# A change to a kernel

A Trainium2 kernel in raw Bass. Each change is traced through the code before it is run; then its result is given, and at the end why.

## The inputs

From the reference program:

~~~python
D_MODEL = 1024
BATCH = 1
SEQ = 256
DEPTH = 2
MIX_WIDTH = D_MODEL
A_HEADS = 8
A_HEAD_DIM = 64
IDX_HEADS = 8
IDX_DIM = 64
TOPK_MAX = 256
Q_BLOCK = 128
B_HEADS = 4
B_KEY_DIM = 64
B_VAL_DIM = 128
GATE_RANK = 16
GATE_TAU = 16.0
CHUNK = 64
D_FF = 2816
N_EXPERTS = 8
TOP_K_EXPERTS = 2
MOE_BLOCK = 256
N_DENSE = (DEPTH + 1) // 2
N_MOE = DEPTH // 2
DN_ALPHA = (2 * DEPTH) ** 0.25
DN_BETA = (8 * DEPTH) ** -0.25
NORM_EPS = 1e-5
A_Q_W = A_HEADS * A_HEAD_DIM
A_K_W = A_HEAD_DIM
A_V_W = A_HEAD_DIM
I_Q_W = IDX_HEADS * IDX_DIM
I_K_W = IDX_DIM
I_W_W = IDX_HEADS
B_Q_W = B_HEADS * B_KEY_DIM
B_K_W = B_HEADS * B_KEY_DIM
B_V_W = B_HEADS * B_VAL_DIM
B_G_W = B_HEADS * B_VAL_DIM
B_A_W = GATE_RANK
SEG_WIDTHS = (A_Q_W, A_K_W, A_V_W, I_Q_W, I_K_W, I_W_W, B_Q_W, B_K_W, B_V_W, B_G_W, B_A_W)
VALUE_SEGS = (2, 8)
PROJ_WIDTH = A_Q_W + A_K_W + A_V_W + I_Q_W + I_K_W + I_W_W + B_Q_W + B_K_W + B_V_W + B_G_W + B_A_W
kernel_name = 'hybrid_dsa_gla_deepnorm_moe'
def setup_inputs(seed: int = 0) -> dict:
    key = jax.random.key(seed)
    ks = jax.random.split(key, 20)
    f32 = jnp.float32
    nrm = lambda k, shape: jax.random.normal(k, shape, f32)
    col_scale = jnp.concatenate([
        jnp.full((w,), DN_BETA if i in VALUE_SEGS else 1.0, f32) for i, w in enumerate(SEG_WIDTHS)])
    return {
        'x': nrm(ks[0], (BATCH, SEQ, D_MODEL)),
        'c': nrm(ks[1], (BATCH, D_MODEL)),
        'w_in': nrm(ks[2], (DEPTH, D_MODEL, PROJ_WIDTH)) * (D_MODEL ** -0.5) * col_scale,
        'w_a2': nrm(ks[3], (DEPTH, GATE_RANK, B_HEADS * B_KEY_DIM)) * (GATE_RANK ** -0.5),
        'b_a': 0.1 * nrm(ks[4], (DEPTH, B_HEADS * B_KEY_DIM)),
        'gla_norm_g': 1.0 + 0.1 * nrm(ks[5], (DEPTH, B_VAL_DIM)),
        'w_out': nrm(ks[6], (DEPTH, MIX_WIDTH, D_MODEL)) * (MIX_WIDTH ** -0.5) * DN_BETA,
        'w_mod': nrm(ks[7], (DEPTH, D_MODEL, 6 * D_MODEL)) * (D_MODEL ** -0.5) * 0.1,
        'b_mod': 0.01 * nrm(ks[8], (DEPTH, 6 * D_MODEL)),
        'ln_g': 1.0 + 0.1 * nrm(ks[9], (DEPTH, 2, D_MODEL)),
        'ln_b': 0.02 * nrm(ks[10], (DEPTH, 2, D_MODEL)),
        'ffn_w_gate': nrm(ks[11], (N_DENSE, D_MODEL, D_FF)) * (D_MODEL ** -0.5),
        'ffn_w_up': nrm(ks[12], (N_DENSE, D_MODEL, D_FF)) * (D_MODEL ** -0.5),
        'ffn_w_down': nrm(ks[13], (N_DENSE, D_FF, D_MODEL)) * (D_FF ** -0.5) * DN_BETA,
        'w_router': nrm(ks[14], (N_MOE, D_MODEL, N_EXPERTS)) * (D_MODEL ** -0.5),
        'b_router': 0.01 * nrm(ks[15], (N_MOE, N_EXPERTS)),
        'moe_w_gate': nrm(ks[16], (N_MOE, N_EXPERTS, D_MODEL, D_FF)) * (D_MODEL ** -0.5),
        'moe_w_up': nrm(ks[17], (N_MOE, N_EXPERTS, D_MODEL, D_FF)) * (D_MODEL ** -0.5),
        'moe_w_down': nrm(ks[18], (N_MOE, N_EXPERTS, D_FF, D_MODEL)) * (D_FF ** -0.5) * DN_BETA,
    }
def setup_inputs(seed=0):
    import zlib
    import numpy as np
    out = dict(_drawn_inputs(seed))
    spreads = {}
    factors = {'b_a': 4.067, 'b_mod': 2.701, 'b_router': 21.744}
    for name, (base, spread) in spreads.items():
        noise = np.random.default_rng([zlib.crc32(name.encode()), seed]).standard_normal(out[name].shape)
        drawn = base * np.exp(spread * noise) if base else spread * noise
        out[name] = __import__('jax').numpy.asarray(drawn.astype(out[name].dtype))
    for name, factor in factors.items():
        out[name] = (out[name] * factor).astype(out[name].dtype)
    return out
~~~

## The kernel

This version passes the check below. Parts that the changes do not touch are left out, as marked.

~~~python
from contextlib import ExitStack
import concourse.bass as bass
from concourse import mybir
F32 = mybir.dt.float32
F32R = mybir.dt.float32r
I32 = mybir.dt.int32
ALU = mybir.AluOpType
ACT = mybir.ActivationFunctionType
AX = mybir.AxisListType
P = 128
D = 1024
KT = D // P
T = 256
TT = T // P
DEPTH = 2
# ... lines 16 to 20 left out
D_FF = 2816
FC = 256
STEPS = D_FF // FC
NE = 8
CHUNK_AT = (0, 1024, 2048)
CHUNK_W = (1024, 1024, 768)
TILES = (8, 8, 6)
HALF = [w // 4 for w in CHUNK_W]
WMAX = 1024
NRAW = 14
GROUPS = 3
SLOTS = GROUPS * 32
PASSES = -(-T // SLOTS)
GU_AT, DOWN_AT = (None, 0, 12, 24), (8, 20, 32)
# ... lines 35 to 40 stand in the diff
ALPHA = (2 * DEPTH) ** 0.25
EPS = 1e-5
NEG = -1.0e30
FILL = -1.0e38
TAKEN = -3.0e38
SQ = 64 ** -0.5
# ... lines 47 to 57 left out
KW = 200
MODS = [(0, 2), (0, 3), (0, 4), (1, 0), (1, 1), (1, 3), (1, 4), (0, 5), (1, 2), (1, 5)]
FIRST_MOD = 2
GATES = {2: 0, 9: 1, 10: 2, 11: 3}
MOD_ROWS = [(m + FIRST_MOD, l, a, k) for m, (l, a) in enumerate(MODS) for k in range(KT)]
ROWS_DENSE, ROWS_MIX1 = 24, 64
# ... lines 64 to 71 stand in the diff
ROW_BUF = (YC + YC + YC + HF + [YC0, X0 + 4, X0 + 2, X0 + 3] + HF + [X0 + i for i in range(8)] + HF
           + (HF + YC) * 10
           + YC + HF + [YC0, X0 + 6, X0 + 4, X0 + 5] + HF + [X0 + i for i in range(4)] + HF)
PT_BANK = (6, 7, 0, 1, 3, 0)
TOKEN_BANK = {1: ((1, 2), (4, 5)), 2: ((0, 1), (2, 3)), 3: ((1, 2), (0, 3))}
KT_ORDER = (4, 5, 6, 7, 0, 1, 2, 3)
YT_BANK, YT_PAIR = (6, 7, 0, 3), (2, 3, 0, 1)
HEAD_GROUPS = [(0, range(p, 8, 2), 128) for p in range(2)] + [(1, range(g + p, g + p + 4, 2), 256) for g in (0, 4) for p in range(2)]
NG = len(HEAD_GROUPS)
def hybrid_decoder(nc, x, c, w_in, w_a2, b_a, gla_norm_g, w_out, w_mod, b_mod, ln_g, ln_b,
# ... lines 82 to 84 left out
    with ctx:
        top = [16640]
        def place(name, shape, dt=F32, at=None):
            size = 4
            for n in shape[1:]:
                size *= n
            size = (size + 31) // 32 * 32
            if at is None:
                at = top[0]
                top[0] += size
            return nc.alloc_sbuf_tensor_at(name, shape, dt, offset=at)
# ... lines 96 to 99 left out
        hT_H = place("hT_H", [P, KT, T], F32R)
        hTL_at = top[0]
        hT_L = place("hT_L", [P, KT, T], F32R)
        hfull_at = top[0]
        hfull = place("hfull", [P, KT, T])
        ycat_at = top[0]
        ycat = place("ycat", [P, TT, D])
        rows_at = top[0]
        g_row = place("g_row", [P, D])
        lng_row = place("lng_row", [P, D])
        lnb_row = place("lnb_row", [P, D])
# ... lines 111 to 120 left out
        ident = place("ident", [P, P])
        slot_id = place("slot_id", [P, P])
        rev8 = place("rev8", [P, NE])
        half_neg = place("half_neg", [P, 8])
        stage_at = top[0]
        stage = place("stage", [P, P])
        stage2 = place("stage2", [P, P])
        ln_cols = place("ln_cols", [P, 64])
        cols = place("cols", [P, P])
        modT = place("modT", [P, DEPTH * 48])
# ... lines 131 to 136 stand in the diff
        rstd = place("rstd", [P, TT])
        shift_n = place("shift_n", [P, TT])
        iw = place("iw", [P, TT, 8])
        top8 = place("top8", [P, 8])
        nmax = place("nmax", [P, TT, A_HEADS])
# ... lines 142 to 147 left out
        wr = place("wr", [P, KT, NE])
        br_row = place("br_row", [P, NE])
# ... lines 150 to 153 left out
        over = top[0]
        raw_g1 = place("raw_g1", [P, KT, FC])
        raw_u1 = place("raw_u1", [P, KT, FC])
        raw_d0 = place("raw_d0", [P, 2, D])
        raw_d1 = place("raw_d1", [P, 2, D])
        d_H = place("d_H", [P, 2, D], F32R)
# ... lines 160 to 162 left out
        end = top[0]
# ... lines 164 to 199 left out
        assert top[0] <= end, (top[0] - end)
        assert end <= 229344, end
        pT1 = place("pT1", [P, 16, P], at=hfull_at)
        top[0] = end
        zeros = place("zeros", [P, 256])
        routed = place("routed", [P, 2, TT, NE])
# ... lines 206 to 209 left out
        rank_tab = place("rank_tab", [P, TT, PASSES * NE + 1])
        gate_tab = place("gate_tab", [P, TT, PASSES * NE + 1])
        rt = [place(f"rt{i}", [P, TT, NE]) for i in range(10)]
        v2 = place("v2", [P, 6, TT])
        tick = place("tick", [P, 8])
        npass_f = place("npass_f", [P, 4])
        npass_i = place("npass_i", [P, 2], I32)
        slots = nc.dram_tensor("slots", [ROWS, D], F32, kind="Internal").ap()
# ... lines 218 to 223 stand in the diff
        mod_row = [[place(f"mod_row{l}_{i}", [P, D], at=at) for i, at in enumerate(
            [hfull_at, hfull_at + 4096, ycat_at, ycat_at + 4096] + [over + (32 if l else 48) * 1024 + 4096 * j for j in range(4 if l else 8)]
            + [over + 56 * 1024, over + 60 * 1024, over + 64 * 1024] * l)]
            for l in range(DEPTH)]
        u_at = [over - 48 * 1024, over - 40 * 1024, over - 8 * 1024, hidT_at]
        uh_at = [over - 32 * 1024, over - 24 * 1024, over - 16 * 1024]
        u_raw = [place(f"u_raw{i}", [P, KT, UNITC], at=at) for i, at in enumerate(u_at)]
        u_low = [place(f"u_low{i}", [P, KT, UNITC], F32R, at=at) for i, at in enumerate(u_at)]
        u_high = [place(f"u_high{i}", [P, KT, UNITC], F32R, at=at) for i, at in enumerate(uh_at)]
        raw_at = [over + 8192 * i for i in (0, 1, 2, 3, 6, 7, 8, 9, -6, -5, -4, -3, -2, -1)]
        assert over + 80 * 1024 <= end
        raw_w = [place(f"raw_w{i}", [P, 2, WMAX], at=raw_at[i]) for i in range(NRAW)]
        one_P = place("one_P", [P, TT, 2, SLOTS], at=over + 40 * 1024)
        heT = [place(f"heT{i}", [P, GROUPS, 8, 32], at=hidT_at + 3072 * i) for i in range(2)]
        he = place("he", [P, GROUPS, 256], at=hidT_at + 8192)
        xg = place("xg", [P, 2, GROUPS, KT, 32], at=hTH_at)
        y_sum = place("y_sum", [P, D], at=hTL_at)
        x_rows = place("x_rows", [P, GROUPS, 256], at=hTL_at + 4096)
        last_G = place("last_G", [P, TT, GROUPS, P], at=rows_at)
        gate3_half = place("gate3_half", [P, 512], at=hfull_at + 6144)
        back = [[place(f"back{t}_{j}", [P, D], at=over + (32 + 8 * t + 4 * j) * 1024) for j in range(2)] for t in range(TT)]
        last_S = place("last_S", [P, GROUPS, T], at=hTH_at)
        y_last = place("y_last", [P, GROUPS, 512], at=hfull_at)
        score, dsel, prob, relu = [score0, score1], [dsel0, dsel1], [prob0, prob1], [relu_a, relu_b]
        xb = [place(f"xb{t}", [P, D], at=over + (32 + 4 * t) * 1024) for t in range(TT)]
        XB, XB_ORDER = ((4, 5), (6, 3)), ((0, 0), (1, 0), (1, 1), (0, 1))
# ... lines 250 to 256 stand in the diff
            f_guH f_guL f_gu f_silu f_hid f_t f_tH f_tL f_dH f_dL f_d
            rt_ps lg8 expd sel rank_ps npass lg_rd xb_ps xsplit G xg_ps xg
            zeroed row_to sent x_rows x_turned y_kept y_all row_back came
            m_used m_silu m_hid m_tH m_oS m_st m_S m_sc m_acc m_y0 m_y1 m_end""".split():
            s[name] = sem("s_" + name)
        row_ld = [sem(f"s_row_ld{i}") for i in range(NROWBUF)]
        mod_ld = row_ld + [sem(f"s_mod_ld{i}") for i in range(NROWBUF, len(FIRST_ROWS))]
# ... lines 264 to 307 left out
        def _(sp):
            for i, (a, k) in enumerate(FIRST_ROWS):
                sp.dma_start(mod_first[:, k, a * D:(a + 1) * D], w_mod[0, k * P:(k + 1) * P, a * D:(a + 1) * D]).then_inc(mod_ld[i], 16)
                if i == 0:
                    sp.dma_start(c_col[:], c.rearrange("a (j p) -> p (a j)", p=P), allow_slow_non_contiguous=True).then_inc(s["c_ld"], 16)
                if i in X_AFTER:
                    t = X_AFTER.index(i)
                    sp.dma_start(x_sb[:, t, :], x[0, t * P:(t + 1) * P, :]).then_inc(s["x_ld"], 16)
            def load_mod_rows(*rows):
                for n in rows:
# ... lines 318 to 320 left out
                    if before is not None:
                        sp.wait_ge(s["row_rd"], before + 1)
                    if n == 0:
                        sp.wait_ge(s["mod_ps"], 1)
# ... lines 325 to 334 left out
                    if n == ROWS_DENSE:
                        sp.wait_ge(s["hT_L"], 4)
                        sp.wait_ge(s["f_gu"], 2)
                        sp.wait_ge(s["x_ln"], 2)
                    if n == ROWS_MIX1:
                        sp.wait_ge(s["x_ln"], 4)
                    sp.dma_start(mod_row[mix][ROW_BUF[n]][:], w_mod[l, k * P:(k + 1) * P, a * D:(a + 1) * D])\
                        .then_inc(row_ld[ROW_BUF[n]], 16)
            def unit_load(l, u):
                if u >= 4:
                    sp.wait_ge(s["proj"], l * NU + u - 3)
                elif l:
                    if u < 2:
                        sp.wait_ge(s["f_guL"], 2 * (STEPS - 2))
                    elif u == 2:
                        sp.wait_ge(s["f_gu"], 2 * (STEPS - 1))
                    else:
                        sp.wait_ge(s["f_d"], 4 * STEPS)
# ... lines 353 to 362 left out
            def dense_gu(q):
# ... lines 364 to 367 left out
                elif q == 2:
                    sp.wait_ge(s["row_rd"], 22)
# ... lines 370 to 401 left out
            def load_down(e, pr, n, c):
                for a in (1, 0, *range(2, TILES[c] // 2)):
# ... lines 404 to 406 left out
                    first = CHUNK_AT[c] + a * 256
                    sp.dma_start(raw_w[i][:].rearrange("p j d -> p (j d)"),
                                 md[e, first:first + 256, :].rearrange("(p j) d -> p (j d)", j=2)).then_inc(m_ld[i], 16)
# ... lines 410 to 434 left out
            for t in range(TT):
                sp.wait_ge(s["x_ln"], 7 + t)
# ... lines 437 to 439 left out
        def _(pool):
            n = [0]
            def link(ins):
                n[0] += 1
                ins.then_inc(s["pool_chain"], 1)
                pool.wait_ge(s["pool_chain"], n[0])
            link(pool.memset(stage[:], 0.0))
            pool.dma_start(stage[0:96, :], b_mod.rearrange("l (j p) -> (l j) p", p=P)).then_inc(s["stage_ld"], 16)
            pool.dma_start(stage[104:108, :], b_a.rearrange("l (j p) -> (l j) p", p=P)).then_inc(s["stage_ld"], 16)
            pool.dma_start(wr[:], w_router[0].rearrange("(k p) e -> p k e", p=P)).then_inc(s["small_ld"], 16)
            pool.dma_start(br_row[:], b_router[0:1, :].broadcast_to([P, NE])).then_inc(s["small_ld"], 16)
            link(pool.memset(ident[:], 0.0))
            link(pool.affine_select(out=ident[:], in_=ident[:], compare_op=ALU.not_equal, fill=1.0, base=0,
# ... lines 453 to 458 left out
            link(pool.iota(dist[:], pattern=[[1, T]], base=-P, channel_multiplier=-1, allow_small_or_imprecise_dtypes=True))
            link(pool.affine_select(out=dist[:], in_=dist[:], compare_op=ALU.is_ge, fill=NEG, base=P,
                                    pattern=[[-1, T]], channel_multiplier=1))
            link(pool.memset(ahead[:], 0.0))
            link(pool.affine_select(out=ahead[:], in_=ahead[:], compare_op=ALU.is_ge, fill=FILL, base=P,
                                    pattern=[[-1, T]], channel_multiplier=1))
            pool.iota(slot_id[:], pattern=[[1, P]], base=0, channel_multiplier=0, allow_small_or_imprecise_dtypes=True)
            pool.iota(rev8[:], pattern=[[-1, NE]], base=NE, channel_multiplier=0, allow_small_or_imprecise_dtypes=True)
            pool.memset(half_neg[:], -0.5).then_inc(s["const"], 1)
            pool.memset(tick[:, 0:1], 0.0).then_inc(s["m_used"], FREE)
            pool.memset(tick[:, 1:2], 0.0).then_inc(s["x_turned"], 1)
            pool.memset(tick[:, 2:3], 0.0).then_inc(s["y_kept"], 16)
            link(pool.memset(zeros[:], 0.0))
            link(pool.memset(stage2[:], 0.0))
            pool.dma_start(stage2[0:32, :], ln_g.rearrange("l s (j p) -> (l s j) p", p=P)).then_inc(s["stage2_ld"], 16)
            pool.dma_start(stage2[32:64, :], ln_b.rearrange("l s (j p) -> (l s j) p", p=P)).then_inc(s["stage2_ld"], 16)
            def load_rows(ph):
                l, k = ph // 2, ph % 2
                pool.dma_start(lng_row[:], ln_g[l, k:k + 1, :].broadcast_to([P, D])).then_inc(s["rows_ld"], 16)
                pool.dma_start(lnb_row[:], ln_b[l, k:k + 1, :].broadcast_to([P, D])).then_inc(s["rows_ld"], 16)
            def norm_power(ph):
                for t in range(TT):
                    pool.wait_ge(s["mv"], ph * TT + t + 1)
                    link(pool.tensor_scalar(veps[:, t:t + 1], mv[:, t, 1:2], EPS, None, ALU.add))
                    rows = pool.tensor_tensor(rstd[:, t:t + 1], veps[:, t:t + 1], half_neg[:, 0:1], ALU.pow)
                    if ph < 3:
                        link(rows)
                        rows = pool.tensor_scalar(shift_n[:, t:t + 1], mv[:, t, 0:1], rstd[:, t:t + 1], -1.0, ALU.mult, ALU.mult)
# ... lines 487 to 494 stand in the diff
            def mixer(l):
                link(pool.memset(wa2[:], 0.0))
                for q in range(4):
                    pool.dma_start(wa2[BLK * q + RANK:BLK * (q + 1), :], w_a2[l]).then_inc(s["wa2_ld"], 16)
                pool.memset(qfP[:], 0.0)
                pool.memset(qxP[:], 0.0).then_inc(s["pads"], 1)
                if l:
# ... lines 502 to 510 stand in the diff
                    pool.tensor_tensor(rms[:, t, :], rms[:, t, :], half_neg[:, 4:8], ALU.pow).then_inc(s["rms"], 1)
            pool.wait_ge(s["mod_ps"], 1)
            gate_bias(0, 2, g_row)
            mixer(0)
            norm_power(0)
# ... lines 516 to 523 stand in the diff
            pool.wait_ge(s["mod_ps"], 10)
            gate_bias(1, 5, gate3_row)
            norm_power(2)
            pool.wait_ge(s["zeroed"], 16 * PASSES * NE)
            pool.wait_ge(s["xsplit"], 4)
            pool.wait_ge(s["row_to"], 1)
# ... lines 530 to 533 left out
            pool.wait_ge(s["x_ln"], 6)
# ... lines 535 to 544 left out
        def _(act):
            A = nc.scalar.activation
            n = [0]
            def link(ins):
                n[0] += 1
                ins.then_inc(s["act_chain"], 1)
# ... lines 551 to 556 stand in the diff
                    act.wait_ge(s["proj"], l * NU + u - 2)
                elif l:
                    act.wait_ge(s["f_gu"], 2 * (STEPS - 1))
                dst, src = u_high[(u - PLAIN) % 3], u_raw[u % 4]
                if u == U_KEYS:
                    A(dst[:, :, 0:P], src[:, :, 0:P], ACT.Copy).then_inc(s["wH"], 1)
                else:
                    A(dst[:], src[:], ACT.Copy).then_inc(s["wH"], 1)
            def evacuate(l, u):
# ... lines 566 to 568 left out
                if u in (U_IQ0, U_IQ1):
                    v = u - U_IQ0
                    last = A(iqT[:, 2 * v:2 * v + 2, :], two, ACT.Copy, scale=SQ)
                elif u in (U_AQ0, U_AQ1):
                    v = u - U_AQ0
                    last = A(aqT[:, 2 * v:2 * v + 2, :], two, ACT.Copy, scale=SQ)
                elif u == U_KEYS:
                    A(ikP[0:64, 0, :], b[64:128, 0:T], ACT.Copy)
                    A(ikP[64:128, 1, :], b[64:128, 0:T], ACT.Copy)
                    own = b[:, T:T + 144].rearrange("p (t h) -> p t h", t=2)
                    A(iw[:], own[:, :, 0:8], ACT.Copy, scale=8 ** -0.5).then_inc(s["ik"], 1)
# ... lines 580 to 595 left out
            def high_of_tokens(ph):
                for h in ((1, 0) if ph else (0, 1)):
                    if ph and h:
                        act.wait_ge(s["hfull_a"], ph * KT)
                    else:
                        act.wait_ge(s["hfull"], ph * KT + (KT if ph else 4 * h + 4))
                    A(hT_H[:, 4 * h:4 * h + 4, :], hfull[:, 4 * h:4 * h + 4, :], ACT.Copy).then_inc(s["hT_H"], 1)
            def normalise(ph):
                for t in range(TT):
# ... lines 605 to 608 left out
                    act.wait_ge(s["xT_ps"], 4 * (ph + 1) + 2 * t + 1)
# ... lines 610 to 637 left out
            def prob_copy(l, g):
                act.wait_ge(s["pt_ps"], l * NG + g + 1)
                dst = pT0[:, 4 * g:4 * g + 4, :] if g < 2 else pT1[:, 4 * (g - 2):4 * (g - 2) + 4, :]
                A(dst, bank[PT_BANK[g]][:].rearrange("p (a b) -> p a b", a=4), ACT.Copy).then_inc(s["pt_sb"], 1)
            def mixer(l):
# ... lines 643 to 660 left out
                for k in range(NG):
                    act.wait_ge(s["idx_ps"], l * NG + k + 1)
                    if k >= 2:
                        act.wait_ge(s["idxacc"], l * NG + k - 1)
                    A(relu[k % 2][:], bank[k % 4][:], ACT.Relu).then_inc(s["relu"], 1)
                act.wait_ge(s["at_ps"], 3 * l + 3)
                A(at_sb[:, 2, :], bank[2][:], ACT.Copy).then_inc(s["at_sb"], 1)
# ... lines 668 to 689 left out
                act.wait_ge(s["row_rd"], 68 if l else 8)
# ... lines 691 to 693 left out
                for i, b in enumerate(YT_BANK):
                    act.wait_ge(s["yT_ps"], 4 * l + i + 1)
                    k = 2 * YT_PAIR[i]
                    A(hT_H[:, k:k + 2, :], bank[b][:].rearrange("p (a t) -> p a t", a=2), ACT.Copy).then_inc(s["yT_H"], 1)
# ... lines 698 to 701 left out
            def dense_conv_gu(q):
# ... lines 703 to 705 left out
                else:
                    act.wait_ge(s["f_gu"], 2 * (q - 1))
                for i, k in enumerate("gu"):
                    act.wait_ge(f_ld[k][2 if q == 2 else b], 16 if q == 2 else 16 * (q // 2 + q % 2))
                    A(gu_H[b][:, :, i * FC:(i + 1) * FC], gate_up_in(q)[i], ACT.Copy).then_inc(s["f_guH"], 1)
            normalise(0)
            high_of_tokens(1)
            def dense_conv_d(q, dst):
                act.wait_ge(f_ld["d"][q % 2], 16 * (q // 2 + 1))
                for j in range(2):
                    if 1 <= q < STEPS - 1:
                        act.wait_ge(s["f_d"], 4 * q)
                    A(dst[:, j, :], raw_d[q % 2][:, j, :], ACT.Copy).then_inc(s["f_dH"], 1)
            def hidden_high(t, b, dst):
                A(dst[:, t], bank[b][:, 0:256].rearrange("p (a t) -> p a t", a=2), ACT.Copy).then_inc(s["f_tH"], 1)
            for q in range(STEPS):
                if q + 1 < STEPS:
                    dense_conv_gu(q + 1)
                act.wait_ge(s["f_gu"], 2 * q + 1)
                if q >= 1:
                    act.wait_ge(s["f_hid"], 2 * q - 1)
                A(silu_g[:, 0, :], bank[0][:, 0:FC], ACT.Silu).then_inc(s["f_silu"], 1)
# ... lines 728 to 735 left out
                act.wait_ge(s["f_gu"], 2 * q + 2)
                if q >= 1:
                    act.wait_ge(s["f_hid"], 2 * q)
                A(silu_g[:, 1, :], bank[1][:, 0:FC], ACT.Silu).then_inc(s["f_silu"], 1)
# ... lines 740 to 747 left out
            act.wait_ge(s["f_t"], 2 * STEPS)
            hidden_high(1, 7, hidT10_H)
            mixer(1)
            def silu_chunk(pr, par, cc):
                E, w = pr * 2 + par, HALF[cc % 3]
                act.wait_ge(s["m_used"], pr * PER_PAIR + (FIRST + par * PER_EXPERT + GU_AT[cc] + KT if cc else KT) + FREE)
                if not isinstance(E, int) or E or cc:
                    act.wait_ge(s["m_tH"], E * 9 + 3 * cc)
                for g in range(GROUPS):
                    A(he[:, g, 0:w].rearrange("s (j b c) -> s j b c", b=2, c=32),
                      bank[g][:, 0:w].rearrange("s (j c b) -> s j b c", b=2, c=32), ACT.Silu).then_inc(s["m_silu"], 1)
            def gathered(r, b):
                act.wait_ge(s["xg_ps"], r + 1)
                A(xg[:, :, :, 2 * r:2 * r + 2, :].rearrange("p i g k n -> p k (i g) n"),
                  bank[b][:, 0:4 * SLOTS].rearrange("p (k a n) -> p k a n", k=2, n=32), ACT.Copy).then_inc(s["xg"], 1)
            def expert_rows(E, pr, n):
                act.wait_ge(s["m_used"], pr * PER_PAIR + FIRST + n + FREE)
                act.wait_ge(s["y_kept"], E * 16 + 16)
# ... lines 766 to 769 left out
                act.wait_ge(s["m_y1"], E + 1)
                act.dma_start(slots[bass.ds(E * SLOTS, SLOTS), :], y_sum[0:SLOTS, :]).then_inc(s["y_kept"], 16)
            def load_tokens(E):
                act.wait_ge(s["x_turned"], E + 1)
# ... lines 774 to 778 left out
            for i, (t, h) in enumerate(XB_ORDER):
                act.wait_ge(s["xb_ps"], i + 1)
                A(xb[t][:, h * 512:(h + 1) * 512], bank[XB[t][h]][:], ACT.Copy).then_inc(s["xsplit"], 1)
# ... lines 782 to 787 left out
            def act_expert(pr, par, final, ends):
                E = pr * 2 + par
# ... lines 790 to 793 left out
                if ends:
                    act.wait_ge(s["y_kept"], E * 16 + 32)
                    A(tick[:, 3:4], tick[:, 0:1], ACT.Copy).then_inc(s["y_all"], 1)
# ... lines 797 to 805 left out
            act.wait_ge(s["modT"], 11)
            act_expert(n_last, 1, True, True)
            for h in range(2):
                p = slice(64 * h, 64 * h + 64)
                A(gate3_half[p, :], gate3_row[p, h * 512:(h + 1) * 512], ACT.Copy).then_inc(s["g3"], 1)
            act.wait_ge(s["m_st"], 1)
            A(last_S[:, 0:2, :], bank[6][:].rearrange("p (g t) -> p g t", g=2), ACT.Copy)
            A(last_S[:, 2, :], bank[7][:, 0:T], ACT.Copy).then_inc(s["m_S"], 1)
        @block.tensor
        def _(pe):
            mm = nc.tensor.matmul
            def mm4(out_ap, lhsT, rhs, start, stop):
                for q in range(4):
                    p = slice(32 * q, 32 * q + 32)
                    last = mm(out_ap[p], lhsT[:, p], rhs, start=start, stop=stop)
                return last
            def transposed_tokens(src, signal):
                for b in range(4):
                    for i in range(2):
                        for t in range(TT):
                            kt = 2 * b + i
                            last = nc.tensor.transpose(bank[b][:, i * T + t * P:i * T + (t + 1) * P],
                                                       src[:, t, kt * P:(kt + 1) * P], ident[:])
                    last.then_inc(s[signal], 1)
            def transposed_tile(ph, t):
                pe.wait_ge(s["x_n"], 2 * ph + t - 1)
                for b in (1, 0):
                    for i in range(4):
                        kt = 4 * b + i
                        last = nc.tensor.transpose(bank[TOKEN_BANK[ph][t][b]][:, i * P:(i + 1) * P],
                                                   ycat[:, t, kt * P:(kt + 1) * P], ident[:])
                    last.then_inc(s["xT_ps"], 1)
            def token_tile(ph, t, kt):
                if kt < 4:
                    pe.wait_ge(s["hfull"], ph * KT + 4 * t + kt + 1)
                else:
                    pe.wait_ge(s["hfull_a"], (ph - 1) * KT + 4 * t + kt - 3)
            def gate_sum(m, banks):
                for h, b in enumerate(banks):
                    last = mm(bank[b][:], ones[:, 0:P], mod_acc[m % 2][:, h * 512:(h + 1) * 512], start=True, stop=True)
                last.then_inc(s["mod_ps"], 1)
            pe.wait_ge(s["const"], 1)
            pe.wait_ge(s["stage_ld"], 32)
            nc.tensor.transpose(bank[7][:, 0:P], stage[:], ident[:]).then_inc(s["stageT"], 1)
            def sum_chunk(acc, o):
# ... lines 851 to 869 stand in the diff
                if u < PLAIN:
                    pe.wait_ge(w_ld[u % 4], unit_landed(l, u))
                    if l and u == U_BQ:
                        for t in range(TT):
                            tok = slice(t * P, (t + 1) * P)
                            for ct in range(2):
                                for kt in KT_ORDER:
                                    if ct == 0:
                                        token_tile(2 * l, t, kt)
                                    last = mm(b[:, ct * T + t * P:ct * T + (t + 1) * P], u_raw[u % 4][:, kt, ct * P:(ct + 1) * P],
                                              hfull[:, kt, tok], start=(kt == KT_ORDER[0]), stop=(kt == KT_ORDER[-1]))
                                if t == 0 and ct == 0:
                                    transposed_tile(2 * l, 1)
                    elif u == U_BA:
                        for kt in range(KT):
                            q = kt % 4 * BLK
                            last = mm(b[q:q + BLK, 0:T], u_raw[u % 4][:, kt, 0:BLK], hfull[:, kt, :], start=(kt < 4), stop=(kt >= 4))
                    else:
                        for ct in range(2):
                            for kt in range(KT):
                                if ct == 0:
                                    pe.wait_ge(s["hfull"], kt + 1)
                                last = mm(b[:, ct * T:(ct + 1) * T], u_raw[u % 4][:, kt, ct * P:(ct + 1) * P], hfull[:, kt, :],
# ... lines 893 to 895 left out
                WH, WL, W = u_high[(u - PLAIN) % 3], u_low[u % 4], u_raw[u % 4]
                pe.wait_ge(s["wL"], l * NSPLIT + u - PLAIN + 1)
                if u == PLAIN:
                    pe.wait_ge(s["hT_L"], 4 * l + 2)
# ... lines 900 to 931 left out
            def head_products(l, lhsT, rhs, groups, free, signal):
                for k in groups:
                    t, heads, keys = HEAD_GROUPS[k]
                    if k >= 4:
                        pe.wait_ge(s[free], l * NG + k - 2)
# ... lines 937 to 956 left out
            def mixer(l):
# ... lines 958 to 962 left out
                pe.wait_ge(s["wa2_ld"], 64 * (l + 1))
# ... lines 964 to 968 left out
                pe.wait_ge(s["ik"], l + 1)
# ... lines 970 to 979 left out
                pe.wait_ge(s["relu"], l * NG + 3)
# ... lines 981 to 987 left out
                pe.wait_ge(s["relu"], NG * (l + 1))
# ... lines 989 to 999 left out
                pe.wait_ge(s["pt_sb"], l * NG + 2)
# ... lines 1001 to 1010 left out
                pe.wait_ge(s["lg_sb"], l * NG + 3)
# ... lines 1012 to 1014 left out
                def prob_blocks():
                    pe.wait_ge(s["lg_sb"], l * NG + NG)
# ... lines 1017 to 1021 left out
                pe.wait_ge(s["pt_sb"], l * NG + 3)
                prob_transposes(l, NG - 1)
                pe.wait_ge(s["pt_sb"], l * NG + NG - 1)
                for h in range(A_HEADS):
                    if h == A_HEADS - 2:
                        pe.wait_ge(s["pt_sb"], l * NG + NG)
# ... lines 1028 to 1031 left out
                for i in range(4):
                    if i % 2 == 0:
                        pe.wait_ge(s["ycat"], 2 * l + 1 + i // 2)
# ... lines 1035 to 1039 left out
                pe.wait_ge(s["row_rd"], 72 if l else 8)
                gate_sum(10 if l else 2, (1, 2))
                for t in range(TT):
                    for i in (2, 3):
                        project_out(l, i, range(4, 8), (t,))
                        project_out(l, i, range(0, 4), (t,))
                        if l == 0 and i == 2 + t:
                            m = i + 1
                            pe.wait_ge(s["row_rd"], (m - 1) * KT)
                            sum_chunk(mod_acc[m % 2], bank[3 * t][:, 0:KT]).then_inc(s["mod_ps"], 1)
                        elif l and t and i == 2:
                            pe.wait_ge(s["row_rd"], len(MOD_ROWS))
# ... lines 1052 to 1080 left out
            for q in range(STEPS):
                p = q - 1
                if q == 0:
                    gate_up_plain(0).then_inc(s["f_gu"], 1)
                else:
                    if q == 1:
                        pe.wait_ge(s["hT_L"], 4)
                    pe.wait_ge(s["f_guL"], 2 * q)
                    pe.wait_ge(s["f_hid"], 2 * p + 1)
                    gate_up(bank[0], lambda k: hT_H[:, k, 0:P], lambda k: hT_L[:, k, 0:P], (q + 1) % 2).then_inc(s["f_gu"], 1)
# ... lines 1091 to 1095 left out
                if q == 0:
                    gate_up_plain(1).then_inc(s["f_gu"], 1)
                else:
                    gate_up(bank[1], lambda k: hT_H[:, k, P:T], lambda k: hT_L[:, k, P:T], (q + 1) % 2).then_inc(s["f_gu"], 1)
# ... lines 1100 to 1105 left out
                if q < STEPS - 1:
                    pe.wait_ge(s["f_hid"], 2 * q + 1)
                    if q in MOD_AT_STEP:
                        m = MOD_AT_STEP[q]
                        pe.wait_ge(s["row_rd"], (m - 1) * KT)
                        pe.wait_ge(s["f_tL"], 2 * q)
                        sum_chunk(mod_acc[m % 2], bank[4][:, T:T + KT]).then_inc(s["mod_ps"], 1)
# ... lines 1113 to 1117 left out
            for t in range(2):
# ... lines 1119 to 1122 left out
                if t == 0:
# ... lines 1124 to 1126 left out
                    pe.wait_ge(s["row_rd"], ROWS_MIX1)
# ... lines 1128 to 1134 left out
            pe.wait_ge(s["modT"], 11)
# ... lines 1136 to 1141 left out
            pe.wait_ge(s["small_ld"], 32)
# ... lines 1143 to 1160 left out
            mm4(bank[7][:, 32:40], ones[:, 0:P], sel[:, 1, :], start=False, stop=True).then_inc(s["rank_ps"], 1)
# ... lines 1162 to 1167 left out
            def gate_up_tile(pr, n, k, c, i, ends=False):
                W = raw_w[(FIRST + n) % NRAW]
                pe.wait_ge(m_ld[(FIRST + n) % NRAW], slot_landed(pr, n, ends))
                cols = W[:, :, 0:CHUNK_W[c]].rearrange("k m (j r) -> k m j r", r=256)
# ... lines 1172 to 1176 left out
            def down_pairs(E, pr, par, n, c, ends):
                pe.wait_ge(s["m_tH"], E * 9 + 3 * c + 3)
                if c == 0:
                    pe.wait_ge(s["m_y1"], E + 1)
                for a in range(TILES[c] // 2):
                    W = raw_w[(FIRST + n + a) % NRAW]
# ... lines 1183 to 1201 left out
            def pe_expert(pr, par, final, ends):
                E = pr * 2 + par
                for cc in (1, 2, 3):
                    if cc < 3 or not ends:
                        if cc == 3:
                            pe.wait_ge(s["xg"], E + 4)
                        pe.wait_ge(s["m_hid"], E * 9 + 3 * cc)
# ... lines 1209 to 1224 left out
            for t in range(TT):
                for g in range(GROUPS):
                    if t == 0:
                        pe.wait_ge(s["m_y1"], n_done + g + 1)
                    for h in range(2):
                        half = slice(64 * h, 64 * h + 64)
                        last = mm(bank[(6, 0)[t] + h][:], last_S[half, g, t * P:(t + 1) * P], y_last[half, g, :],
# ... lines 1232 to 1235 left out
        def _(dve):
            V = nc.vector
            n = [0]
            def link(ins):
                n[0] += 1
                ins.then_inc(s["dve_chain"], 1)
                dve.wait_ge(s["dve_chain"], n[0])
            def conditioning(l, a, o):
# ... lines 1244 to 1253 stand in the diff
            last.then_inc(s["modT"], 1)
            dve.wait_ge(s["modT"], 1)
            def gate_apply(m, banks, row):
                dve.wait_ge(s["mod_ps"], m)
                dve.wait_ge(s["brow_ld"], 16 * (GATES[m] + 1))
                for h, b in enumerate(banks):
                    cc = slice(h * 512, (h + 1) * 512)
                    last = V.scalar_tensor_tensor(out=row[:, cc], in0=bank[b][:], scalar=1.0, in1=row[:, cc],
                                                  op0=ALU.add, op1=ALU.add)
                last.then_inc(s["modT"], 1)
            def modulate_first():
                for kt in range(KT):
                    dve.wait_ge(s["xT_ps"], kt // 2 + 1)
                    V.tensor_scalar(hfull[:, kt, :], bank[kt // 2][:, (kt % 2) * T:(kt % 2 + 1) * T],
                                    modT[:, 8 + kt:9 + kt], modT[:, kt:kt + 1], ALU.mult, ALU.add).then_inc(s["hfull"], 1)
            def modulate(ph, t):
                dve.wait_ge(s["xT_ps"], 4 * ph + 2 * t + 2)
                b = bank[TOKEN_BANK[ph][t][0]]
                for kt in range(4):
                    V.tensor_scalar(hfull[:, kt, t * P:(t + 1) * P], b[:, kt * P:(kt + 1) * P], ln_mod[:, ph - 1, 0, kt:kt + 1],
                                    ln_mod[:, ph - 1, 1, kt:kt + 1], ALU.mult, ALU.add).then_inc(s["hfull"], 1)
            def norm_and_modulation(ph):
# ... lines 1276 to 1279 left out
                V.tensor_tensor(ln_mod[:, ph, 1, :], ln_mod[:, ph, 1, :], modT[:, base:base + 8], ALU.add).then_inc(s["lnm"], 1)
                dve.wait_ge(s["lnm"], ph + 1)
            def low_of_tokens(ph):
                for i, h in enumerate((1, 0) if ph else (0, 1)):
                    k = slice(4 * h, 4 * h + 4)
                    dve.wait_ge(s["hT_H"], 2 * ph + i + 1)
                    V.tensor_tensor(hT_L[:, k, :], hfull[:, k, :], hT_H[:, k, :].bitcast(F32), ALU.subtract)\
                        .then_inc(s["hT_L"], 1)
            def condition_rows(rows):
                for n in rows:
                    m, l, a, k = MOD_ROWS[n]
                    row, acc = mod_row[int(n >= ROWS_MIX1)][ROW_BUF[n]], mod_acc[m % 2][:]
                    dve.wait_ge(row_ld[ROW_BUF[n]], row_landed(n))
                    if n:
                        dve.wait_ge(s["row_rd"], n)
                    if k == 0:
                        if m >= 4:
                            dve.wait_ge(s["mod_ps"], m - 2)
# ... lines 1298 to 1301 left out
                    last.then_inc(s["row_rd"], 1)
# ... lines 1303 to 1309 left out
            def layer_norm(ph, terms):
                dve.wait_ge(s["modT"], (2, 9, 10)[ph])
                dve.wait_ge(s["rows_ld"], 32 * (ph + 1))
                if ph:
                    norm_and_modulation(ph)
                for t in range(TT):
# ... lines 1316 to 1322 left out
                    if ph == 0 and t == 0:
                        dve.wait_ge(s["mod_ps"], 4)
                        conditioning(0, 4, bank[3][:, 0:KT]).then_inc(s["modT"], 1)
                        dve.wait_ge(s["modT"], 4)
# ... lines 1327 to 1333 left out
            def norm_out(ph):
                for t in range(TT):
                    dve.wait_ge(s["x_n"], TT * ph + t + 1)
                    link(V.tensor_tensor(x_sb[:, t, :], ycat[:, t, :], lng_row[:], ALU.mult))
                    V.tensor_tensor(x_sb[:, t, :], x_sb[:, t, :], lnb_row[:], ALU.add).then_inc(s["x_ln"], 1)
            def indexer(l):
                for k, (t, heads, keys) in enumerate(HEAD_GROUPS):
                    dve.wait_ge(s["relu"], l * NG + k + 1)
# ... lines 1342 to 1351 left out
                    dve.wait_ge(s["idxacc"], l * NG + k + 1)
# ... lines 1353 to 1363 left out
            def decay(l):
# ... lines 1365 to 1378 left out
                V.tensor_tensor(dec0[:].rearrange("p a (j b) -> p (a j) b", b=BLK), blocks,
                                mid.broadcast_to([P, 2 * T // BLK, BLK]), ALU.subtract).then_inc(s["decay"], 1)
# ... lines 1381 to 1387 left out
            def decay_products(l):
                dve.wait_ge(s["evac"], l * NIN + U_BK + 1)
                dve.wait_ge(s["pads"], l + 1)
# ... lines 1391 to 1402 left out
            def logits(l, groups):
                for k in groups:
                    t, heads, keys = HEAD_GROUPS[k]
                    dve.wait_ge(s["lg_ps"], l * NG + k + 1)
# ... lines 1407 to 1411 left out
                    if k in (1, NG - 1):
                        dve.wait_ge(s["lg_sb"], l * NG + k + 1)
                        V.tensor_reduce(nmax[:, t, :], prob[t][:], AX.X, ALU.max, negate=True).then_inc(s["nmax"], 1)
            def masked(l):
                for tb in range(2):
                    dve.wait_ge(s["at_ps"], 3 * l + tb + 1)
                    V.tensor_tensor(at_sb[:, tb, :].rearrange("p (h t) -> p h t", h=4),
                                    bank[6 + tb][:].rearrange("p (h t) -> p h t", h=4),
                                    upper_eq[:].unsqueeze(1).broadcast_to([P, 4, P]), ALU.mult).then_inc(s["at_msk"], 1)
# ... lines 1421 to 1433 left out
            def mixer(l):
# ... lines 1435 to 1439 left out
                if l == 0:
                    dve.wait_ge(s["stageT"], 2)
# ... lines 1442 to 1475 left out
                last.then_inc(s["ycat"], 1)
                attended(l, 1, 1).then_inc(s["ycat"], 1)
                for i, b in enumerate(YT_BANK):
                    dve.wait_ge(s["yT_H"], 4 * l + i + 1)
                    k = slice(2 * YT_PAIR[i], 2 * YT_PAIR[i] + 2)
                    V.tensor_tensor(hT_L[:, k, :], bank[b][:].rearrange("p (a t) -> p a t", a=2),
                                    hT_H[:, k, :].bitcast(F32), ALU.subtract).then_inc(s["yT_L"], 1)
# ... lines 1483 to 1490 left out
                if l == 0:
                    dve.wait_ge(s["mod_ps"], 3)
                    conditioning(0, 3, bank[0][:, 0:KT]).then_inc(s["modT"], 1)
# ... lines 1494 to 1515 left out
            for q in range(STEPS):
# ... lines 1517 to 1537 left out
                if q in MOD_AT_STEP:
                    conditioning(*MODS[MOD_AT_STEP[q] - FIRST_MOD], bank[4][:, T:T + KT]).then_inc(s["modT"], 1)
# ... lines 1540 to 1543 left out
            dve.wait_ge(s["f_tH"], 2 * STEPS)
            hidden_low(1, 7, hidT10_L, hidT10_H)
            gate_apply(9, (0, 1), g_row)
            def dense_terms(t):
                dve.wait_ge(s["f_d"], 4 * STEPS - (4 if t == 0 else 0))
# ... lines 1549 to 1555 left out
            dve.wait_ge(s["small_ld"], 32)
# ... lines 1557 to 1575 left out
            V.tensor_tensor(sel[:], oh1, oh2, ALU.add).then_inc(s["sel"], 1)
# ... lines 1577 to 1610 left out
            at, of, more, other, spare, turn = [row_f[:, i] for i in range(6)]
# ... lines 1612 to 1621 left out
            V.tensor_copy(row_to[:], at).then_inc(s["row_to"], 1)
# ... lines 1623 to 1632 left out
            def hidden_chunk(pr, par, cc):
                E, w = pr * 2 + par, HALF[cc % 3]
                def blocks(g):
                    dve.wait_ge(s["m_hid"], E * 9 + 3 * cc + (g + 1))
                    V.transpose(heT[(par + cc) % 2][:, g, 0:w // 32, :].rearrange("s n c -> s (n c)"), he[:, g, 0:w]).then_inc(s["m_tH"], 1)
                for g in range(GROUPS):
                    dve.wait_ge(s["m_silu"], E * 9 + 3 * cc + g + 1)
# ... lines 1640 to 1644 left out
            def expert_rows(E):
                for g in range(GROUPS):
                    dve.wait_ge(s["m_y0"], E * GROUPS + (g + 1))
# ... lines 1648 to 1651 left out
            def turn_tokens(E, par):
                dve.wait_ge(s["x_rows"], E * 64 + 64)
# ... lines 1654 to 1656 left out
                dve.wait_ge(s["x_turned"], E + 2)
                V.memset(tick[:, 4:5], 0.0).then_inc(s["xg"], 1)
            def accumulate(E, quarters, banks):
                for i, b in zip(quarters, banks):
# ... lines 1661 to 1663 left out
                    V.scalar_tensor_tensor(out=a, in0=bank[b][:], scalar=gate_tab[:, t, bass.ds(E, 1)],
                                           in1=a, op0=ALU.mult, op1=ALU.add).then_inc(s["m_acc"], 1)
            hidden_chunk(0, 0, 0)
            def dve_expert(pr, par, final, ends):
                E = pr * 2 + par
# ... lines 1669 to 1709 left out
            dve.wait_ge(s["rows_ld"], 32 * 4)
# ... lines 1711 to 1714 left out
            for t in range(TT):
                dve.wait_ge(s["rstd"], 3 * TT + t + 1)
                V.scalar_tensor_tensor(out=x_sb[:, t, :], in0=x_sb[:, t, :], scalar=rstd[:, t:t + 1], in1=lnb_row[:],
                                       op0=ALU.mult, op1=ALU.add).then_inc(s["x_ln"], 1)
# ... lines 1719 to 1736 left out
~~~

## The check

Each version is built for the chip and then run in the instruction-level simulator with its race detector on. The run must end, and the outputs must be finite and agree with the reference within bounds. A version can fail by a data race, a semaphore race, a deadlock, NaN or inf, wrong values, a read of memory that it has not written, or a refusal by the build. The simulator fills memory that was never written with NaN and refuses most reads of bytes that still belong to an earlier tile.

## Change 1, to the kernel above

~~~diff
--- before.py
+++ after.py
@@ -35,6 +35,7 @@
 PER_EXPERT, FIRST = 35, 8
 PER_PAIR = 2 * PER_EXPERT
 ROWS = (PASSES * NE + 1) * SLOTS
+CLEAR_AT = (*range(5, 17), 17, 17, 18, 18, 19, 19, 20, 20, 21, 21, 22, 22)
 FREE = 8
 LAST1, LAST2 = NE // 2 - 1, PASSES * NE // 2 - 1
 UNITC = 256
@@ -64,8 +65,8 @@
 ROWS_AT_STEP = (0, 5, 5, 5, 5, 4, 4, 4, 4, 4, 0)
 MOD_AT_STEP = {3: 5, 5: 6, 6: 7, 8: 8}
 FIRST_ROWS = [(1, k) for k in range(4)] + [(a, k + 4 * a) for k in range(4) for a in (1, 0)] + [(0, k) for k in range(4, 8)]
-X_AFTER = (9, 11)
-TOKENS_AFTER = 13
+X_AFTER = (5, 7)
+TOKENS_AFTER, SCALE_AFTER = 7, 12
 HF0, HF1, YC0, YC1, X0 = range(5)
 NROWBUF = X0 + 8
 HF, YC = [HF0, HF1], [YC0, YC1]
@@ -131,6 +132,7 @@
         ln_mod = place("ln_mod", [P, 3, 2, KT], at=stage_at)
         c_act = place("c_act", [P, KT])
         c_col = place("c_col", [P, KT])
+        half_of = place("half_of", [P, 2])
         stats = place("stats", [P, TT, 2, 6])
         mv = place("mv", [P, TT, 2])
         veps = place("veps", [P, TT])
@@ -218,6 +220,7 @@
         assert top[0] <= 229344, top[0]
         spare_at = top[0]
         mod_first = place("mod_first", [P, KT, 2 * D], at=over)
+        c_wide = place("c_wide", [P, KT, 32], at=over + 64 * 1024)
         top[0] = spare_at
         mod_acc = [place(f"mod_acc{i}", [P, D]) for i in range(2)]
         assert top[0] <= 229344, top[0]
@@ -250,7 +253,7 @@
         gate3_row = mod_acc[0]
         bank = [ctx.enter_context(nc.psum_tensor(f"bank{i}", [P, 512], F32)) for i in range(8)]
         s = {}
-        for name in """const c_ld x_ld stage_ld stage2_ld small_ld rows_ld wa2_ld pads stageT cols_rd cact ik row_rd mod_ps modT x_ln xT_ps hfull hT_H hT_L
+        for name in """const c_ld x_ld stage_ld stage2_ld small_ld rows_ld wa2_ld pads stageT cols_rd cact rows_ps mod_sum ik row_rd mod_ps modT x_ln xT_ps hfull hT_H hT_L
             brow_ld gn_ld wH wL proj evac idx_ps relu idxacc dve_chain act_chain pool_chain z_ps az decay
             qe ke kx_e kfac_rd gla_in hfull_a lnm wo at_ps at_sb at_msk o_ps ssq rms lg_ps lg_sb nmax pexp pt_ps pt_sb pv_ps ycat
             yT_ps yT_H yT_L mv rstd x_n g3 stored
@@ -487,8 +490,9 @@
                     rows.then_inc(s["rstd"], 1)
             def gate_bias(l, a, row):
                 pool.dma_start(row[:], b_mod[l:l + 1, a * D:(a + 1) * D].broadcast_to([P, D])).then_inc(s["brow_ld"], 16)
-            def clear_slots(first, end):
-                for E in range(first, end):
+            def clear_slots():
+                for E in range(PASSES * NE):
+                    pool.wait_ge(s["f_gu"], CLEAR_AT[E])
                     rows = slice((E + 1) * SLOTS, (E + 2) * SLOTS)
                     pool.dma_start(slots[rows, :].rearrange("r (a c) -> r a c", a=4),
                                    zeros[0:SLOTS, :].unsqueeze(1).broadcast_to([SLOTS, 4, 256])).then_inc(s["zeroed"], 16)
@@ -502,9 +506,6 @@
                     pool.wait_ge(s["x_ln"], 4)
                 load_rows(2 * l)
                 pool.dma_start(gnorm[:], gla_norm_g[l:l + 1, :].broadcast_to([P, B_DV])).then_inc(s["gn_ld"], 16)
-                if l == 0:
-                    pool.wait_ge(s["lg_ps"], 2)
-                    clear_slots(0, PASSES * NE // 2)
                 for t in range(TT):
                     pool.wait_ge(s["ssq"], l * TT + t + 1)
                     link(pool.tensor_scalar(rms[:, t, :], ssq[:, t, :], 1.0 / B_DV, EPS, ALU.mult, ALU.add))
@@ -516,8 +517,7 @@
             gate_bias(0, 5, g_row)
             pool.wait_ge(s["x_ln"], 2)
             load_rows(1)
-            pool.wait_ge(s["f_gu"], 2 * STEPS - 6)
-            clear_slots(PASSES * NE // 2, PASSES * NE)
+            clear_slots()
             norm_power(1)
             gate_bias(1, 2, g_row)
             mixer(1)
@@ -551,6 +551,9 @@
                 act.wait_ge(s["act_chain"], n[0])
             act.wait_ge(s["c_ld"], 16)
             A(c_act[:], c_col[:], ACT.Silu).then_inc(s["cact"], 1)
+            A(c_wide[:], c_col[:].unsqueeze(2).broadcast_to([P, KT, 32]), ACT.Silu).then_inc(s["cact"], 1)
+            act.wait_ge(s["rows_ps"], 1)
+            A(ycat[:, 0, 0:512], bank[4][:], ACT.Copy).then_inc(s["mod_sum"], 1)
             def conv_unit(l, u):
                 act.wait_ge(w_ld[u % 4], unit_landed(l, u))
                 if u >= PLAIN + 3:
@@ -851,19 +854,26 @@
                 for k in range(KT):
                     last = mm4(o[:, k:k + 1], acc[:, k * P:(k + 1) * P], ones[:, 0:1], start=True, stop=True)
                 return last
-            pe.wait_ge(s["cact"], 1)
+            pe.wait_ge(s["cact"], 2)
             for i, (a, k) in enumerate(FIRST_ROWS):
-                pe.wait_ge(mod_ld[i], 16)
-                for j in range(KT):
-                    first = a * D + j * P
-                    last = mm4(bank[6][:, a * KT + j:a * KT + j + 1], mod_first[:, k, first:first + P], c_act[:, k:k + 1],
-                               start=(i == 0 and j == 0), stop=(i == 2 * KT - 1 and j == KT - 1))
+                if a == 0:
+                    pe.wait_ge(mod_ld[i], 16)
+                    for h in range(2):
+                        p = 32 * (2 * (k % 2) + h)
+                        last = mm(bank[4][p:p + 32, :], c_wide[:, k, :], mod_first[:, k, h * 512:h * 512 + 512], start=(k < 2), stop=(k >= KT - 2))
                 if i == TOKENS_AFTER:
-                    pe.wait_ge(s["cols_rd"], 1)
+                    pe.wait_ge(s["cols_rd"], 2)
                     pe.wait_ge(s["stage2_ld"], 32)
                     nc.tensor.transpose(bank[7][:, 0:P], stage2[:], ident[:]).then_inc(s["stageT"], 1)
                     pe.wait_ge(s["x_ld"], 32)
                     transposed_tokens(x_sb, "xT_ps")
+                if i == SCALE_AFTER:
+                    pe.wait_ge(s["mod_sum"], 1)
+                    sum_chunk(ycat[:, 1, :], bank[6][:, KT:2 * KT])
+            last.then_inc(s["rows_ps"], 1)
+            pe.wait_ge(s["mod_sum"], 2)
+            for j in range(KT):
+                last = mm4(bank[6][:, j:j + 1], ycat[:, 0, j % 4 * P:j % 4 * P + P], half_of[:, j // 4:j // 4 + 1], start=True, stop=True)
             last.then_inc(s["mod_ps"], 1)
             def project(l, u, between=None):
                 b = bank[4 + u % 2]
@@ -1244,10 +1254,25 @@
                 c0 = 48 * l + 8 * a
                 return V.scalar_tensor_tensor(out=modT[:, c0:c0 + 8], in0=o, scalar=0.0 if a % 3 == 0 else 1.0,
                                               in1=cols[:, c0:c0 + 8], op0=ALU.add, op1=ALU.add)
-            dve.wait_ge(s["stageT"], 1)
-            V.tensor_copy(cols[:], bank[7][:, 0:P]).then_inc(s["cols_rd"], 1)
+            dve.wait_ge(s["const"], 1)
+            V.tensor_tensor(half_of[:], ident[:, 0:64:32], ident[:, 64:P:32], ALU.add).then_inc(s["cols_rd"], 1)
             dve.wait_ge(s["cact"], 1)
-            dve.wait_ge(s["cols_rd"], 1)
+            for i, (a, k) in enumerate(FIRST_ROWS):
+                if a == 0:
+                    continue
+                dve.wait_ge(mod_ld[i], 16)
+                w, acc = mod_first[:, k, D:2 * D], ycat[:, 1, :]
+                if k == 0:
+                    link(V.tensor_scalar(acc, w, c_act[:, 0:1], None, ALU.mult))
+                else:
+                    last = V.scalar_tensor_tensor(out=acc, in0=w, scalar=c_act[:, k:k + 1], in1=acc, op0=ALU.mult, op1=ALU.add)
+                    if k < KT - 1:
+                        link(last)
+                if k == 3:
+                    dve.wait_ge(s["stageT"], 1)
+                    V.tensor_copy(cols[:], bank[7][:, 0:P]).then_inc(s["cols_rd"], 1)
+            last.then_inc(s["mod_sum"], 1)
+            dve.wait_ge(s["cols_rd"], 2)
             dve.wait_ge(s["mod_ps"], 1)
             for a in range(2):
                 last = conditioning(0, a, bank[6][:, a * KT:(a + 1) * KT])
~~~

### Trace

**Step 1. The hunks.**
- `CLEAR_AT`: a new tuple of `f_gu` thresholds.
- `X_AFTER` becomes (5, 7), `TOKENS_AFTER` 7, and `SCALE_AFTER` 12 is new.
- `half_of` [P,2] takes 32 bytes below `over`.
- `c_wide` [P,8,32] sits at `over + 64 * 1024`.
- Semaphores `rows_ps` and `mod_sum` are new.
- Pool: `clear_slots` covers all blocks, paced by `f_gu`. The early half and its `lg_ps` wait go.
- ACT: writes `c_wide`, then copies bank 4 into `ycat[:, 0, 0:512]`.
- PE: shift rows go as 32-row matmuls into bank 4, scale rows through `sum_chunk` into bank 6, and a final fold into bank 6.
- DVE: builds `half_of`, sums the scale rows in `ycat[:, 1, :]`, and copies `cols` in mid-loop.

**Step 2. Order of FIRST_ROWS.** Indices 0..4 are (1,0)..(1,4). Then come 5 (0,0), 6 (1,5), 7 (0,1), 8 (1,6), 9 (0,2), 10 (1,7), 11 (0,3) and 12..15 (0,4)..(0,7). For each `a`, k ascends. Index 15 has a = 0, so `last` after the PE loop is the matmul of k = 7, h = 1, and `rows_ps` rides on the final product.

**Step 3. Bank 4 accumulation.** With p = 32·(2·(k%2)+h), k = 0 writes quadrants 0 and 1 with start, and k = 1 writes quadrants 2 and 3 with start. k = 2..5 accumulate, and k = 6 and 7 stop. Could one start erase another group's bits? The Trainium skill's PSUM page puts the cleared zone at bank × written quadrants, and the four groups own separate quadrants. The output is [32,512] fp32, exactly one bank. The stationary operand `c_wide[:, k, :]` is [128,32] and the moving one is [128,512]; both are F32 in SBUF. Transposes between them use banks 0..3 and 7, and `sum_chunk` uses bank 6.

**Step 4. The fold.** Quadrants hold (even k, h0), (even k, h1), (odd k, h0), (odd k, h1), each repeated on 32 rows. `ident[:, 0:64:32]` gives columns 0 and 32, and `ident[:, 64:P:32]` gives 64 and 96. So `half_of[:, 0]` = e0+e64 and `half_of[:, 1]` = e32+e96. For j = 0, block 0 with h0 is taken. For j = 5, block 1 (`j % 4`) with column 1 gives D positions 512+128.., which is 5·128. For j = 7, block 3 with h1 gives 896. All are right. Only one row per quadrant is selected, so the 32 copies are not counted 32 times.

**Step 5. Bank 6.** `sum_chunk` fills columns 8..15 and the fold fills 0..7, every column with start. Does a later start destroy columns 8..15? It clears bits, not data, and those columns are final. `conditioning` reads a = 0 at 0..7 and a = 1 at 8..15, behind `mod_ps` 1, which follows both on PE.

**Step 6. `mod_sum`.** It has two producers. PE waits for 1 at i = 12 and needs DVE's sum. Can ACT's increment meet that wait? ACT first executes `act.wait_ge(s["rows_ps"], 1)`, and PE raises `rows_ps` only after passing the wait. Only DVE can supply the first. The wait for 2 needs both, so bank 4 has been read and `ycat[:, 0]` written. `project` later reuses bank 4 behind it.

**Step 7. `cact` and `cols_rd`.** `cact` has two ACT increments in order; the ACT queue is strict FIFO. DVE waits 1 for `c_act`, PE waits 2 for `c_wide`. `cols_rd` goes up at `half_of` and at the `cols` copy, both on DVE. PE's `wait_ge(s["cols_rd"], 2)` covers reuse of bank 7 and also `half_of`. Whether a left-out line uses `cols_rd` again (the copy of the second transpose is not printed) cannot be read here.

**Step 8. Deadlock.** DVE reaches the `cols` copy after index 3 and `stageT` 1, which PE raises before its loop on `const` and `stage_ld`. PE at i = 7 therefore gets 2. `x_ld` 32 comes after SP loads 5 and 7. At i = 12 PE needs DVE's rows up to index 10, which are DMA only. ACT waits on `rows_ps`, and PE meanwhile needs only `cact` 2, raised before it. No cycle.

**Step 9. DVE's sum.** k = 0 writes `acc`, and k = 1..6 are linked in-place updates, each waited through `dve_chain`. k = 7 carries `mod_sum`. The same-engine hazard from the vector page is met by these waits. The `cols` copy at k = 3 touches other bytes. `w` and `acc` are two SBUF tensors from partition 0, so they start in one quadrant. `half_of` reads `ident` after `const`; Pool's ident writes are linked ahead of that increment. `ones` lies in unprinted setup lines, and PE passed `const` before using it.

**Step 10. Bytes of `ycat`, `mod_first`, `c_wide`.** `mod_first` is 8·2048·4 = 65536 bytes, ending exactly at `over + 64K`, and `c_wide` takes the next 1024. `mod_row[0][8]` also begins there, and mod_row entries 2 and 3 are `ycat`. Can a row load overwrite them too early? SP executes `wait_ge(s["mod_ps"], 1)` before row 0. That increment follows PE's last reads, and through `mod_sum` also DVE's reads of `mod_first` and ACT's write. Pool's mixer memsets wait on `mod_ps` 1 too. `u_at` entries 0..2 end at or below `over`. `hidT_at` is not printed, but `he` lives at `hidT_at + 8192` beside raw_w buffers covering 48K..80K, so it is hardly at 64K.

**Step 11. Shared load semaphores.** `mod_ld[0..12]` are `row_ld`. Later increments come only behind `mod_ps` 1, after both the PE and DVE waits for 16. No later increment can meet a first wait.

**Step 12. Pool clears.** PASSES = 3 gives 24 clears; `CLEAR_AT` has 12+12 = 24 entries. `f_gu` rises twice in each of 11 steps to 22, the largest entry. E = 0 waits 5, E = 12 waits 17, E = 23 waits 22. Destination blocks are 1..24 of 25, and the later wait `16 * PASSES * NE` = 384 matches. Pool now stays until 22, and the next duty, `norm_power(1)`, needs `mv` from after the dense layer; printed dense steps need nothing from Pool. The removed `lg_ps` wait stood before the `ssq` waits that guard `rms`. `zeros` is linked early.

**Step 13. Operand legality and space.** The `unsqueeze(2).broadcast_to` input to ACT is a stride-0 read with output [P,8,32]. The tensor_scalar takes a [P,1] pointer. `half_of` adds 32 bytes; the total cannot be formed from printed lines.

**Step 14. Weighing.** No fault appears in the printed lines. The riskiest new access is the use of `ycat` and `c_wide` beneath later row buffers, closed by SP's wait on `mod_ps` 1 and PE's `wait_ge(s["mod_sum"], 2)`. What remains open is a possible unseen `cols_rd` count and the 32 bytes. The forecast is a pass.

Verdict before the run: it passes the check (chance of passing: 86 in 100).

### Result

The version passed the check. It also gave the right result on a Trainium2 chip.

## Why change 1 passed

A near version failed with a data race:

~~~text
RaceCondition: Serialization hazard (Pool instruction with Q7 core 0 writing SBUF partitions 32-47 then Pool instruction with Q7 core 2 writing SBUF partitions 32-47): the earlier instruction is Pool instruction #24 and engine Pool is only synchronized with Pool instructions through #22 when the current instruction issues; two Q7 cores both reading, or both writing, the same 16 SBUF partitions at the same time can corrupt data and hang the Pool engine (seen on trn2 hardware). Make the Pool engine wait for the earlier instruction's completion before it issues the current one.
Earlier instruction:
[cut]
~~~

From that version to this one (the hunks that bear on the fault; 8 others are left out):

~~~diff
--- before.py
+++ after.py
@@ -467,7 +468,4 @@
             pool.iota(slot_id[:], pattern=[[1, P]], base=0, channel_multiplier=0, allow_small_or_imprecise_dtypes=True)
             pool.iota(rev8[:], pattern=[[-1, NE]], base=NE, channel_multiplier=0, allow_small_or_imprecise_dtypes=True)
-            link(pool.memset(half_of[:], 0.0))
-            for q in range(4):
-                pool.memset(half_of[32 * q:32 * q + 1, q % 2:q % 2 + 1], 1.0)
             pool.memset(half_neg[:], -0.5).then_inc(s["const"], 1)
             pool.memset(tick[:, 0:1], 0.0).then_inc(s["m_used"], FREE)
@@ -1264,8 +1255,23 @@
                 return V.scalar_tensor_tensor(out=modT[:, c0:c0 + 8], in0=o, scalar=0.0 if a % 3 == 0 else 1.0,
                                               in1=cols[:, c0:c0 + 8], op0=ALU.add, op1=ALU.add)
-            dve.wait_ge(s["stageT"], 1)
-            V.tensor_copy(cols[:], bank[7][:, 0:P]).then_inc(s["cols_rd"], 1)
+            dve.wait_ge(s["const"], 1)
+            V.tensor_tensor(half_of[:], ident[:, 0:64:32], ident[:, 64:P:32], ALU.add).then_inc(s["cols_rd"], 1)
             dve.wait_ge(s["cact"], 1)
-            dve.wait_ge(s["cols_rd"], 1)
+            for i, (a, k) in enumerate(FIRST_ROWS):
+                if a == 0:
+                    continue
+                dve.wait_ge(mod_ld[i], 16)
+                w, acc = mod_first[:, k, D:2 * D], ycat[:, 1, :]
+                if k == 0:
+                    link(V.tensor_scalar(acc, w, c_act[:, 0:1], None, ALU.mult))
+                else:
+                    last = V.scalar_tensor_tensor(out=acc, in0=w, scalar=c_act[:, k:k + 1], in1=acc, op0=ALU.mult, op1=ALU.add)
+                    if k < KT - 1:
+                        link(last)
+                if k == 3:
+                    dve.wait_ge(s["stageT"], 1)
+                    V.tensor_copy(cols[:], bank[7][:, 0:P]).then_inc(s["cols_rd"], 1)
+            last.then_inc(s["mod_sum"], 1)
+            dve.wait_ge(s["cols_rd"], 2)
             dve.wait_ge(s["mod_ps"], 1)
             for a in range(2):
~~~

The easiest place to break was `half_of`, which needs ones at partitions 0, 32, 64 and 96. Here DVE builds it in one full-height instruction, `V.tensor_tensor(half_of[:], ident[:, 0:64:32], ident[:, 64:P:32], ALU.add)`, after `dve.wait_ge(s["const"], 1)`. Pool's writes of `ident` are linked ahead of that increment, and PE's `pe.wait_ge(s["cols_rd"], 2)` covers its read.

The near version had Pool write the ones: a linked memset, then four unlinked `pool.memset(half_of[32 * q:32 * q + 1, q % 2:q % 2 + 1], 1.0)`, then the full-height `half_neg` memset. By the message, Q7 core 0 writes partitions 32-47 in the earlier instruction and core 2 does in the later. That fits a start at partition 32 (q = 1), followed by a start at 0. The synced #22 is likely the linked memset, #24 the q = 1 memset, and the later one `half_neg`, since the cut message names no tensors.

The rule comes from the message: two cores both reading, or both writing, the same 16 partitions need a completion wait or an explicit drain between their instructions. The bytes need not overlap. The remaining printed Pool setup computes on full-height tiles, so each core keeps its own partitions.

The trace in hindsight. The forecast was right. Step 9 decided it: `half_of` is a DVE write after `const`, from linked `ident` writes. Steps 3, 4 and 6 also hold: four quadrant groups in bank 4, selector columns e0+e64 and e32+e96, and a first `mod_sum` that only DVE can supply. Step 11 is off by one: `NROWBUF` is `X0 + 8` = 12, so only `mod_ld[0..11]` are `row_ld`, and index 12 has a semaphore of its own; its conclusion stands. Step 10 guessed that `hidT_at` is "hardly at 64K", step 9 left `ones` to unprinted setup, and step 7 left open further use of `cols_rd`. The pass in the simulator settles these for the check, along with the 32 bytes of step 13; the chip run gave the right result too. The trace never examined how Pool's Q7 cores map to start partitions, the hazard this version avoids by leaving `half_of` to DVE.

To carry over. When a constant with ones at scattered partitions is added, check which engine writes it: Pool instructions with different start partitions can put different Q7 cores on the same 16 partitions, and where both write, or both read, them, then need a completion wait or an explicit drain between them, even if their bytes differ.
